# A change to a kernel

A Trainium2 kernel in raw Bass. Each change is traced through the code before it is run; then its result is given, and at the end why.

## The inputs

From the reference program:

~~~python
D_MODEL = 1024
BATCH = 1
SEQ = 512
DEPTH = 1
GRID_W = 64
CTX_LEN = 256
N_HEADS_NA = 8
HEAD_DIM_NA = 64
WIN_H = 8
WIN_W = 16
NA_QCOLS = 16
NA_KCOLS = 32
N_HEADS_MLA = 8
MLA_Q_RANK = 768
MLA_KV_RANK = 256
MLA_NOPE_DIM = 64
MLA_ROPE_DIM = 32
MLA_V_DIM = 64
D_FF = 2816
ROPE_BASE = 10000.0
RMS_EPS = 1e-6
ATTN_QBLOCK = 128
N_MOD = 9
HALF_STEP = 0.5
NA_WIDTH = N_HEADS_NA * HEAD_DIM_NA
MLA_QK_DIM = MLA_NOPE_DIM + MLA_ROPE_DIM
IN_SPLITS = (NA_WIDTH, 2 * NA_WIDTH, 3 * NA_WIDTH, 3 * NA_WIDTH + MLA_Q_RANK,
             3 * NA_WIDTH + MLA_Q_RANK + MLA_KV_RANK,
             3 * NA_WIDTH + MLA_Q_RANK + MLA_KV_RANK + MLA_ROPE_DIM)
IN_COLS = IN_SPLITS[-1] + 2 * D_MODEL
PLE_DIM = 256
ML_HEADS = 4
ML_DQK = 128
ML_DV = 256
ML_CONV = 4
ML_CHUNK = 64
SW_Q_HEADS = 16
SW_KV_HEADS = 4
SW_HEAD_DIM = 64
SW_WINDOW = 128
D_FF_2 = 4 * D_MODEL
EPS = 1e-6
ML_QK_W = ML_HEADS * ML_DQK
ML_V_W = ML_HEADS * ML_DV
SW_Q_W = SW_Q_HEADS * SW_HEAD_DIM
def setup_inputs(seed=0):
    out = dict(first_inputs(seed))
    for name, value in second_inputs(seed + 1).items():
        if name != "x":
            out[name + "_2"] = value
    return out
def setup_inputs(seed=0):
    import zlib
    import numpy as np
    out = dict(_drawn_inputs(seed))
    spreads = {}
    factors = {'norm_g': 4.601,
     'b_gate': 3.954,
     'g_q_lora': 8.0,
     'g_kv_lora': 8.0,
     'rpb': 8.0,
     'mlstm_norm_g_2': 4.099,
     'sinks_2': 36.306,
     'norm_ple_g_2': 35.088}
    for name, (base, spread) in spreads.items():
        noise = np.random.default_rng([zlib.crc32(name.encode()), seed]).standard_normal(out[name].shape)
        drawn = base * np.exp(spread * noise) if base else spread * noise
        out[name] = jnp.asarray(drawn.astype(out[name].dtype))
    for name, factor in factors.items():
        out[name] = (out[name] * factor).astype(out[name].dtype)
    return out
~~~

## The kernel

This version passes the check below. Parts that the changes do not touch are left out, as marked.

~~~python
from contextlib import ExitStack
import numpy as np
import concourse.bass as bass
from concourse import mybir
F32 = mybir.dt.float32
ALU = mybir.AluOpType
ACT = mybir.ActivationFunctionType
AX = mybir.AxisListType
P = 128
D = 1024
KC = D // P
S = 512
CTX = 256
T = S + CTX
# ... lines 15 to 22 left out
QK_D = NOPE + ROPE
# ... lines 24 to 105 left out
CONST, N_CONST = _places([("ident", P), ("ones", P), ("rot", QK_D), ("cos", S), ("sin", S), ("select", 4 * P),
# ... lines 107 to 113 left out
def build(nc, xT, cB, w_ada, params, consts, weights, rpb, pT, out):
    with ExitStack() as ctx:
        def sb(name, n):
            return ctx.enter_context(nc.sbuf_tensor(name, [P, n], F32))
        def sem(name):
            return ctx.enter_context(nc.semaphore(name))
        def view(t, at, a, b):
            return t[:, at:at + a * b].rearrange("p (a b) -> p a b", a=a)
        bank = ctx.enter_context(nc.psum_tensor("banks", [P, 8, 512], F32))
# ... lines 123 to 127 left out
        tmp_t = sb("scratch_b", 2 * T)
# ... lines 129 to 143 left out
        TMP = view(tmp_t, 0, 2, T)
        SQ5 = view(sq_t, 0, 3, S)
        TMP5 = view(tmp_t, 0, 3, S)
# ... lines 147 to 153 left out
        def par(name, i=0, n=1, rows=P):
            return prm[0:rows, PARAM[name] + i:PARAM[name] + i + n]
        def con(name, i, n, rows=P):
            return cst[0:rows, CONST[name] + i:CONST[name] + i + n]
        ident, ones = con("ident", 0, P), con("ones", 0, P)
# ... lines 159 to 175 left out
        def mla_turned(u):
            return (tmp_t if u % 4 < 2 else bias_t)[:, u % 2 * T:(u % 2 + 1) * T]
# ... lines 178 to 185 left out
        def row_sum(buffer, rows, i, p, n=1):
            if buffer < 2 and i == 0:
                return rows[:, 2 * p:2 * (p + n):2, HALF:S]
            if buffer == 2 and i == 0:
                t, at = (bias_t, 10 * HALF) if p < 2 else (bm_t, 0)
            elif buffer == 1 and i == 3:
                t, at = (sq_t, 2 * S) if p < 2 else (tmp_t, 2 * S)
# ... lines 193 to 199 left out
        SQA, SQB = sq_t[:, 0:2 * S], tmp_t[:, 0:2 * S]
# ... lines 201 to 212 left out
        landed = [sem(f"weights_landed_{i}") for i in range(RING)]
        unit_begun = sem("unit_begun")
        inputs_landed, rpb_landed, stored = sem("inputs_landed"), sem("rpb_landed"), sem("output_stored")
        consts_landed = sem("consts_landed")
        N_LOADS = 4
        dve_c = sem("dve_chain")
        def stages(count, name, *signals):
            shared = {s: sem(f"{name}_{s}") for s in signals}
            return [dict(shared, base=i * KC, turn=i) for i in range(count)]
        def st(name, *signals):
            return stages(1, name, *signals)[0]
        ada = st("ada", "c_landed", "silu", "landed0", "landed1", "landed2", "landed3", "landed4", "landed5", "pair_landed0", "pair_landed1", "done", "got")
        p_landed = sem("p_landed")
        up1 = st("up1", "done", "act", "free")
        down1, out1 = stages(2, "sublayer", "done", "free", "sq", "sq_used")
        out2 = dict(st("add", "done"), base=KC)
        n0 = st("norm_0", "sq", "sq_used", "root", "scaled", "ready")
        na, nb = (st(f"norm_{n}", "y_root", "xnew", "sq", "sq_used", "root", "scaled", "ready") for n in ("a", "b"))
        nmix, nmlp, nfin = stages(3, "norm_late", "xnew", "sq", "sq_used", "root", "ready")
        nmix["y_root"] = sem("norm_mix_y_root")
        nple = st("norm_ple", "root", "ready")
        proj = st("proj", "done", "act", "dve")
        vt = st("vt", "done", "act", "dve")
        ana = st("att_na", "s", "bias", "max", "exp", "norm", "t", "tc", "pv", "oc")
        amla = st("att_mla", "s", "max", "exp", "norm", "t", "tc", "pv", "oc")
        asw = st("att_sw", "s", "biased", "max", "exp", "norm", "t", "tc", "pv", "oc")
        lora = st("lora", "sq", "sq_used", "root", "normed")
        gen = st("mla_gen", "kr", "kr_roped", "q", "qc", "rot", "q_roped", "k", "kc", "v", "vc")
        mrg1, mrg2 = stages(2, "merge", "done", "gate", "free")
        ple = st("ple", "done", "gate", "free")
        conv = st("conv", "raw", "mixed", "ready")
        prj2 = st("proj2", "done", "act", "dve")
        gate = st("gates", "pre", "exp", "lf", "soft", "rows", "cols", "ready")
        ml = st("mlstm", "bcast", "minus_m", "diag", "e", "s", "w", "used", "acc", "floor", "num", "sq", "ssq", "root", "head")
        og = st("ogate", "done", "act", "gate", "free")
        sums, sums_c, prod = sem("weight_sums"), sem("weight_sums_chain"), sem("fast_products")
        snap, c11, took = sem("first_copied"), sem("c11_taken"), sem("products_taken")
# ... lines 250 to 255 stand in the diff
        def q_blocks(b):
            dst = QA[:, b, :].rearrange("p (j r c) -> p r j c", j=N_BLK, r=GRID_H)
            return dst, bank[:, 2 * (b % 3), :].rearrange("p (r j c) -> p r j c", r=GRID_H, j=N_BLK)
        def v_blocks(b):
            s = b % 3
            pairs = [(VA[:, b - 8, j * 256:(j + 1) * 256].rearrange("p (r w) -> p r w", w=K_COLS),
                      grid_cols(bank[:, 2 * s, :], K_START[j])) for j in range(N_BLK)]
            return pairs + [(VA[:, b - 8, N_BLK * 256:], bank[:, 2 * s + 1, 0:CTX])]
        def slot(n, at=0, k=UNIT):
            base = (n % RING) * UNIT + at
            return ring[:, base:base + k]
        def zones(v):
            return [bank[:, 3 * (v % 2) + i, 0:HALF] for i in range(3)]
        def rounds(eng, lo, hi, body):
            with eng.Fori(lo, hi) as i:
                body(i)
        @block.sync
        def _(sp):
            def claim(n, i=0):
                if n + (0 if isinstance(i, int) else RING) >= RING:
                    sp.wait_ge(unit_begun, i * RING + (n - RING + 2))
            def load(n, unit, i, floats):
                claim(n, i)
                src = weights[unit + RING * i] if isinstance(i, int) else \
                    weights[bass.ds(i * RING + unit, 1)].rearrange("o p f -> p (o f)")
                sp.dma_start(slot(n, 0, floats), src[:, 0:floats]).then_inc(landed[n % RING], 16)
            def load_pair(n, part, o, half, at, tiles):
                claim(n)
                u, step = (BASE[part] + 4 * o, 1) if half is None else (BASE[part] + 4 * o + half, 2)
                src = weights[u:BASE[part] + 4 * o + 4:step, :, at * P:(at + tiles) * P]
                dst = slot(n, 0, src.shape[0] * tiles * P).rearrange("p (u f) -> p u f", u=src.shape[0])
                sp.dma_start(dst, src.rearrange("u p f -> p u f")).then_inc(landed[n % RING], 16)
            sp.wait_ge(inputs_landed, 16 * N_LOADS)
            for name, part, first_unit, count, floats in STREAM:
                n, whole = SEQ[name], 0
                if isinstance(first_unit, tuple):
                    for o in range(count):
                        load_pair(n + o, part, o, *first_unit)
                    continue
                unit = BASE[part] + first_unit
                if count // RING >= 2:
                    whole = count // RING
                    first = 1 if n < RING else 0
                    for j in range(RING * first):
                        load(n + j, unit + j, 0, floats)
                    def body(i):
                        for j in range(RING):
                            load(n + j, unit + j, i, floats)
                    rounds(sp, first, whole, body)
                for j in range(whole * RING, count):
                    load(n + j, unit + j, 0, floats)
            for k in range(0, KC, 2):
                sp.wait_ge(nfin["ready"], nfin["base"] + k + 2)
                sp.dma_start(out.rearrange("(k p) t -> p k t", p=P)[:, k:k + 2, :],
                             H[:, k:k + 2, 0:S]).then_inc(stored, 16)
            sp.wait_ge(stored, 16 * KC // 2)
        @block.tensor
        def _(pe):
            def begin(n, i=0):
                pe.wait_ge(landed[n % RING], i * 16 + 16 * (n // RING + 1))
            def mm(o, w, r, start, stop, first=False):
                ins = nc.tensor.matmul(o, w, r, start=start, stop=stop)
                if first:
                    ins.then_inc(unit_begun, 1)
                return ins
            def sum_squares(g, k, parts, banks, count=KC):
                pe.wait_ge(g["sq"], g["base"] + k + 1)
                for (a, b, _), n in zip(parts, banks):
# ... lines 324 to 329 stand in the diff
            def swiglu_up(g, n, i, s, parts):
                begin(n, i)
                for w in range(2):
                    for k in range(KC):
                        for a, b, c in parts:
                            o = bank[:, 3 * s + w, 0:S] if c == 0 else bank[:, 3 * s + 2, w * CTX:(w + 1) * CTX]
                            last = mm(o, slot(n, (w * KC + k) * P, P), H[:, k, a:b], k == 0, k == KC - 1,
                                      w == 0 and k == 0 and c == 0)
                last.then_inc(g["done"], 1)
            def out_chunks(g, free, n, i, o0, tiles, rhs, parts, per_unit, sums=None, peel=False):
                unit = -1
                for j in range(2):
                    if not (peel):
                        pe.wait_ge(free, o0 + (g["base"] + j - 1))
                    for t in range(tiles):
                        at = j * tiles + t
                        new = at // per_unit != unit
                        unit = at // per_unit
                        if new:
                            begin(n + unit, i)
                        for a, b, c in parts:
                            last = mm(bank[:, 2 * j + c, 0:b - a], slot(n + unit, (at % per_unit) * P, P),
                                      rhs[:, t, a:b], t == 0, t == tiles - 1, new and c == 0)
                    last.then_inc(g["done"], 1)
                    if sums and sums[0] is not g and not (peel and j == 0):
                        sg, banks = sums
                        pe.wait_ge(sg["sq"], o0 + (sg["base"] + j))
                        for (a, b, _), q in zip(parts, banks):
                            last = nc.tensor.matmul(bank[:, q, 0:b - a], ones, SQ[:, 1 - j, a:b],
                                                    start=(peel and j == 1), stop=False)
                        last.then_inc(sg["sq_used"], 1)
            def fast(v, rows, buffer, totals=None, freed=None):
                n, kp = unit_of(v)
                za, zb, zc = zones(v)
# ... lines 364 to 368 left out
                def rows_raw(j, l):
                    return lambda p: rows[:, 2 * p + j, l * HALF:(l + 1) * HALF]
                def rows_total(i):
                    return lambda p: row_sum(buffer, rows, i, p)[:, 0, :]
# ... lines 373 to 421 left out
            def out_projection(g, free, name, tiles, rhs, parts, per_unit, sums):
# ... lines 423 to 431 left out
                if sg is g:
                    pe.wait_ge(sg["sq_used"], sg["base"] + KC - 1)
                    for (a, b, _), q in zip(parts, banks):
                        nc.tensor.matmul(bank[:, q, 0:b - a], ones, TMP[:, 0, a:b], start=True, stop=False)
                    pe.wait_ge(sg["sq"], sg["base"] + KC)
                    for (a, b, _), q in zip(parts, banks):
# ... lines 438 to 441 left out
            def merged(g, name, per_branch, branch_a, branch_b, rows_ready=None):
                for o in range(KC):
# ... lines 444 to 446 left out
                    for q, rows in ((0, branch_a), (1, branch_b)):
# ... lines 448 to 451 left out
                        for k in range(per_branch):
                            if rows_ready is not None and o == 0 and q == 0:
                                pe.wait_ge(rows_ready, k + 1)
                            last = mm(bank[:, 4 * s + 2 + q, :], slot(n, (KC + k) * P, P), rows[:, k, :],
# ... lines 456 to 476 left out
                                    start=True, stop=True)
                            last.then_inc(g["t"], 1)
                            turned += 1
                    if i >= 3 and (i - 3) % together == together - 1:
                        u = i - 3
                        pe.wait_ge(g["tc"], upto[u + 1])
                        out = u // per_out
                        if u % per_out == together - 1 and out >= o_banks:
                            pe.wait_ge(g["oc"], out - o_banks + 1)
                        values(u).then_inc(g["pv"], 1)
            def first_two(g, n, parts, ready):
                begin(n)
                begin(n + 1)
                for k in range(KC):
                    pe.wait_ge(ready, len(parts) * (k + 1))
                    for s in range(2):
                        for w in range(2):
                            for a, b, c in parts:
                                o = bank[:, 3 * s + w, 0:S] if c == 0 else bank[:, 3 * s + 2, w * CTX:(w + 1) * CTX]
                                last = nc.tensor.matmul(o, slot(n + s, (w * KC + k) * P, P), H[:, k, a:b],
                                                        start=k == 0 and (c == 0 or w == 0), stop=k == KC - 1,
                                                        skip_group_check=True)
                                if (k, s) in ((0, 0), (KC - 1, 1)) and w == 0 and c == 0:
                                    last.then_inc(unit_begun, 1)
                        if k == KC - 1:
                            last.then_inc(g["done"], 1)
            def up_rounds(g, name, parts, ready):
                def body(i, first=False, count=RING, f0=0):
                    if first:
                        first_two(g, SEQ[name], parts, ready)
                    for j in range(2 if first else 0, count):
                        pe.wait_ge(g["free"], RING * i + (f0 + j - 1))
                        swiglu_up(g, SEQ[name] + f0 + j, i, j % 2, parts)
                body(0, first=True)
# ... lines 511 to 521 stand in the diff
                parts = LAT if b < 4 or 12 <= b < 18 else BOTH
                if b % 2 == 0:
                    begin(n)
                if b >= 3:
                    pe.wait_ge(proj["dve"] if (b - 3) % 2 else proj["act"], (b - 3) // 2 + 1)
                m = QK_D if b == 20 else P
                for k in range(KC):
                    if b == 0:
                        pe.wait_ge(na["ready"], 2 * (k + 1))
                    w = slot(n, ((b % 2) * KC + k) * P, P) if b < 20 else slot(n, k * QK_D, QK_D)
                    for x, y, c in parts:
                        last = mm(bank[0:m, 2 * s + c, 0:y - x], w, H[:, k, x:y], k == 0, k == KC - 1,
                                  b % 2 == 0 and k == 0 and c == 0)
                last.then_inc(proj["done"], 1)
            pe.wait_ge(proj["act"], 11)
            pe.wait_ge(proj["dve"], 10)
            for v in range(10):
                if v >= 4:
                    pe.wait_ge(vt["dve"] if v % 2 else vt["act"], (v - 4) // 2 + 1)
                for c in range(4):
                    last = nc.tensor.transpose(bank[:, v % 4, c * P:(c + 1) * P], VA[:, c, v * P:(v + 1) * P], ident)
                last.then_inc(vt["done"], 1)
            pe.wait_ge(vt["act"], 5)
            pe.wait_ge(vt["dve"], 5)
            def na_scores(u):
                h, j = head_of(u)
                e = NA_D * (h % 2)
                b = NA_S[u % 4]
                q = QA[e:e + NA_D, h // 2, j * P:(j + 1) * P]
                return [lambda: nc.tensor.matmul(bank[:, b, 0:256].rearrange("p (r w) -> p r w", w=K_COLS), q,
                                                 grid_cols(KA[e:e + NA_D, h // 2, 0:S], K_START[j]), start=True, stop=True),
                        lambda: nc.tensor.matmul(bank[:, b, 256:512], q, KA[e:e + NA_D, h // 2, S:T], start=True,
                                                 stop=True)]
            for w in range(16 + 3):
# ... lines 556 to 597 left out
            nc.tensor.matmul(bank[0:QK_D, 3, :], con("rot", 0, QK_D, QK_D), KR[0:QK_D, 0:S], start=True,
                             stop=True).then_inc(gen["kr"], 1)
            for h in range(NA_HEADS):
# ... lines 601 to 611 left out
                if h >= 1:
# ... lines 613 to 615 left out
                    nc.tensor.matmul(bank[0:QK_D, 6 + (h - 1) % 2, :], con("rot", 0, QK_D, QK_D),
# ... lines 617 to 619 left out
            nc.tensor.matmul(bank[0:QK_D, 7, :], con("rot", 0, QK_D, QK_D), QM[0:QK_D, 7, :], start=True,
# ... lines 621 to 630 left out
                for k in range(KVR):
                    last = mm(bank[0:NOPE, 2 * (h % 2) + 1, 0:CTX], slot(n, (h * KVR + k) * NOPE, NOPE),
                              CKV[:, k, S:T], k == 0, k == KVR - 1)
                last.then_inc(gen["k"], 1)
            n = SEQ["ukv_v"]
            begin(n)
            for t in range(6):
                if t >= 2:
                    pe.wait_ge(gen["vc"], t - 1)
                for k in range(KVR):
                    last = mm(bank[:, 4 + t % 2, :], CKV[:, k, t * P:(t + 1) * P], slot(n, k * 512, 512),
                              k == 0, k == KVR - 1, t == 0 and k == 0)
                last.then_inc(gen["v"], 1)
            pe.wait_ge(gen["kc"], NA_HEADS)
            pe.wait_ge(gen["vc"], 6)
            pe.wait_ge(gen["q_roped"], NA_HEADS)
            def mla_scores(u):
                h, b = head_of(u)
                q = QM[0:QK_D, h, b * P:(b + 1) * P]
                nc.tensor.matmul(bank[:, 2 * (u % 2), :], q, KM[0:QK_D, h, 0:S], start=True, stop=True)
                return nc.tensor.matmul(bank[:, 2 * (u % 2) + 1, 0:CTX], q, KM[0:QK_D, h, S:T], start=True, stop=True)
            def mla_values(u):
                h, b = head_of(u - 1)
                for c in range(6):
                    for e in range(2):
                        last = nc.tensor.matmul(bank[V_D * e:V_D * (e + 1), 6 + h // 2 % 2, b * P:(b + 1) * P],
                                                VM[:, c, V_D * (h + e):V_D * (h + e + 1)],
                                                mla_turned(u - 1 + e)[:, c * P:(c + 1) * P],
                                                start=(c == 0), stop=(c == 5))
                return last
            attention(amla, NA_HEADS * 4, mla_scores,
                      lambda u: [[(PM[:, u % 3, c * P:(c + 1) * P], DIAG[:, u % 4, :]) for c in r]
                                 for r in (range(3), range(3, 6))],
                      mla_values, amla["exp"], (4, 5), 2, 8, 2)
            pe.wait_ge(amla["oc"], NA_HEADS // 2)
# ... lines 666 to 672 stand in the diff
            fast_up([V_UP2[f] for f in range(16, FF)])
# ... lines 674 to 680 stand in the diff
                    begin(n)
                if b >= 4:
                    pe.wait_ge(conv["mixed"], b - 3)
                for k in range(KC):
                    if b == 0:
                        pe.wait_ge(nmix["ready"], k + 1)
                    last = mm(bank[:, b % 4, :], slot(n, ((b % 2) * KC + k) * P, P), H[:, k, 0:S], k == 0,
                              k == KC - 1, b % 2 == 0 and k == 0)
                last.then_inc(conv["raw"], 1)
            pe.wait_ge(conv["mixed"], 8)
            for b in range(20):
                if b >= 4:
                    pe.wait_ge(prj2["dve"] if b % 2 else prj2["act"], (b - 4) // 2 + 1)
                n = SEQ["v_m"] + b // 2
                if b % 2 == 0:
                    begin(n)
                if b < 8 or b >= 18:
                    for q in range(2):
                        tt = 2 * (b % 2) + q
                        for k in range(KC):
                            last = mm(bank[:, b % 4, q * 256:(q + 1) * 256], H[:, k, tt * P:(tt + 1) * P],
                                      slot(n, k * 256, 256), k == 0, k == KC - 1, b % 2 == 0 and q == 0 and k == 0)
                else:
                    for k in range(KC):
                        last = mm(bank[:, b % 4, :], slot(n, ((b % 2) * KC + k) * P, P), H[:, k, 0:S], k == 0,
                                  k == KC - 1, b % 2 == 0 and k == 0)
                last.then_inc(prj2["done"], 1)
            n = SEQ["if_m"]
            begin(n)
            for k in range(KC):
                last = mm(bank[0:36, 6, :], slot(n, k * 36, 36), H[:, k, 0:S], k == 0, k == KC - 1, k == 0)
            last.then_inc(gate["pre"], 1)
            pe.wait_ge(prj2["act"], 10)
# ... lines 714 to 754 left out
            pe.wait_ge(gate["rows"], 1)
            for c in range(4):
                last = nc.tensor.transpose(bank[:, 7, c * 4:(c + 1) * 4], ROWS[0:4, 2, c * P:(c + 1) * P],
                                           con("ident", 0, 4, 4))
            last.then_inc(gate["cols"], 1)
            pe.wait_ge(gate["ready"], 1)
            for h in range(X_HEADS):
                if h >= 1:
                    pe.wait_ge(ml["floor"], h)
                    pe.wait_ge(ml["root"], h)
                nc.tensor.matmul(bank[:, 0, :], con("select", h * P, P, 4), ROWS[0:4, 3, :], start=True, stop=True)
                nc.tensor.matmul(bank[:, 1, :], con("select", h * P, P, 4), ROWS[0:4, 4, :], start=True,
                                 stop=True).then_inc(ml["bcast"], 1)
                for c in range(5):
                    if c < 4:
                        if 4 * h + c >= 2:
                            pe.wait_ge(ml["w"], 4 * h + c - 1)
                        nc.tensor.matmul(bank[:, 2 + c % 2, 0:S - c * P], QK[:, 4 + h, c * P:(c + 1) * P],
                                         QK[:, h, c * P:S], start=True, stop=True).then_inc(ml["s"], 1)
                    if c >= 1:
                        d = c - 1
                        pe.wait_ge(ml["w"], 4 * h + d + 1)
                        if d == 0:
                            if h == 0:
                                pe.wait_ge(og["act"], 2)
                            else:
                                pe.wait_ge(ml["num"], h)
                        for v in range(2):
                            nc.tensor.matmul(bank[:, 4 + v, d * P:S], VX[:, d, (2 * h + v) * P:(2 * h + v + 1) * P],
                                             TMP5[:, d % 2, 0:S - d * P], start=(d == 0), stop=(d == 3))
                        nc.tensor.matmul(bank[:, 6, d * P:S], ones, TMP5[:, d % 2, 0:S - d * P], start=(d == 0),
                                         stop=(d == 3)).then_inc(ml["used"], 1)
                og_chunk(OG_IN[h][0])
                for v in range(2):
                    pe.wait_ge(ml["sq"], 2 * h + v + 1)
                    last = nc.tensor.matmul(bank[:, 0, :], ones, SQ5[:, v, :], start=(v == 0), stop=(v == 1))
                last.then_inc(ml["ssq"], 1)
                for b in OG_IN[h][1:]:
                    og_chunk(b)
            pe.wait_ge(ml["root"], X_HEADS)
            pe.wait_ge(og["act"], 8)
# ... lines 796 to 801 stand in the diff
            fast_up([V_UP3[j] for j in range(8, 12)])
            fast_down(V_DOWN3[1], 1, FF + 8, TOTALS_3[2])
            fast_up([V_UP3[j] for j in range(12, 16)])
# ... lines 805 to 810 stand in the diff
                s = o % 2
                begin(n)
                if o >= 2:
                    pe.wait_ge(ple["free"], o - 1)
                for k in range(KC):
                    if o == 0:
                        pe.wait_ge(nple["ready"], nple["base"] + k + 1)
                    mm(bank[:, 2 * s, :], slot(n, k * P, P), H[:, k, 0:S], k == 0, k == KC - 1, k == 0)
                for k in range(2):
                    last = mm(bank[:, 2 * s + 1, :], slot(n, (KC + k) * P, P), PE2[:, k, :], k == 0, k == 1)
                last.then_inc(ple["done"], 1)
                if o >= 2:
                    sum_squares(nfin, o - 2, LAT, (6,)).then_inc(nfin["sq_used"], 1)
            for o in range(KC - 2, KC):
                sum_squares(nfin, o, LAT, (6,)).then_inc(nfin["sq_used"], 1)
        @block.scalar
        def _(act):
            A = nc.scalar.activation
            act.dma_start(CS, cB).then_inc(ada["c_landed"], 16)
            act.dma_start(prm[:, :], params).then_inc(inputs_landed, 16)
            act.dma_start(X[:, 0:4, :], xT[:, 0:4, :]).then_inc(inputs_landed, 16)
            act.dma_start(X[:, 4:8, :], xT[:, 4:8, :]).then_inc(inputs_landed, 16)
            act.dma_start(cst[:, 0:2 * P], consts[:, 0:2 * P]).then_inc(inputs_landed, 16)
            act.dma_start(cst[:, 2 * P:], consts[:, 2 * P:]).then_inc(consts_landed, 16)
            def norm_squares(g, width, per_chunk):
                for k in range(KC):
                    if per_chunk:
                        act.wait_ge(g["xnew"], g["base"] + per_chunk * (k + 1))
                    if k >= 2:
                        act.wait_ge(g["sq_used"], g["base"] + k - 1)
                    A(SQ[:, k % 2, 0:width], X[:, k, 0:width], ACT.Square).then_inc(g["sq"], 1)
            def root(g, parts, banks, signal, features):
                for (a, b, _), n in zip(parts, banks):
                    A(rs[:, a:b], bank[:, n, 0:b - a], ACT.Sqrt, bias=eps, scale=1.0 / features).then_inc(signal, 1)
            def norm(g, parts, shift):
                act.wait_ge(g["sq_used"], g["base"] + KC)
                root(g, parts, (6, 5), g["root"], D)
                if shift is not None:
                    for k in range(KC):
                        for c, (a, b, col) in enumerate(parts):
                            act.wait_ge(g["scaled"], len(parts) * k + c + 1)
                            if shift == 0:
                                act.wait_ge(ada["got"], k + 2)
                            A(H[:, k, a:b], H[:, k, a:b], ACT.Identity,
                              bias=MODS[:, shift * KC + k, col:col + 1]).then_inc(g["ready"], 1)
# ... lines 856 to 915 left out
            def last_down(v0, rows, g):
                for m in range(4):
                    fast_snap(v0 + m)
                    if m >= 1:
                        squares(v0, m - 1, rows, g)
                squares(v0, 3, rows, g)
            def squares(v0, m, rows, g):
# ... lines 923 to 925 left out
                A((SQA if m == 0 else SQB).rearrange("p (k t) -> p k t", k=2), rows[:, 2 * m:2 * m + 2, 0:S],
# ... lines 927 to 1081 left out
            A(ROWS[0:4, 5, :], ROWS[0:4, 5, :], ACT.Ln, bias=con("ones", 0, 1, 4)).then_inc(gate["soft"], 1)
# ... lines 1083 to 1152 left out
        def _(dve):
# ... lines 1154 to 1163 left out
            def norm(g, parts, scale, shifted):
# ... lines 1165 to 1167 left out
                for k in range(KC):
                    for a, b, col in parts:
                        V.scalar_tensor_tensor(H[:, k, a:b], X[:, k, a:b], scale(k, col), rs[:, a:b], ALU.mult,
                                               ALU.mult).then_inc(g["scaled"] if shifted else g["ready"], 1)
# ... lines 1172 to 1234 left out
            def row_sums_of(buffer, rows, groups, which):
                def raw(j, l, p, n):
                    return rows[:, 2 * p + j:2 * (p + n):2, l * HALF:(l + 1) * HALF]
                def each(i, a, b):
                    for p, n in groups(i):
                        V.tensor_tensor(row_sum(buffer, rows, i, p, n), a(p, n), b(p, n),
# ... lines 1241 to 1243 left out
                def total(i):
                    return lambda p, n: row_sum(buffer, rows, i, p, n)
# ... lines 1246 to 1260 left out
            def fast_heads(v, last22, pair=None):
                s1, u2, u3, _, _ = tmps(v % 2)
                _, zb, zc = zones(v)
# ... lines 1264 to 1295 left out
            def up2_unit(v, f):
                _, u2, u3, x22, g1 = tmps(v % 2)
# ... lines 1298 to 1307 left out
            def up3_unit(v, j):
# ... lines 1309 to 1315 left out
                rows = hr[:, t:t + 2, :]
                V.scalar_tensor_tensor(rows, rows, 0.0, rows, ALU.max, ALU.mult).then_inc(hid, 1)
# ... lines 1318 to 1325 left out
            def down_add(v, o, old1, old2, new1, new2, hidden=None, pair=None):
                _, u2, u3, x22, _ = tmps(v % 2)
# ... lines 1328 to 1363 left out
                    mark(V.tensor_tensor(SQ5[:, s, :], SQ5[:, s, :], bank[:, 4 * s + 2, :], ALU.mult))
                    dve.wait_ge(g["gate"], 2 * (g["base"] + o) + 2)
                    link(V.tensor_tensor(TMP5[:, s, :], TMP5[:, s, :], bank[:, 4 * s + 3, :], ALU.mult))
                    V.tensor_tensor(dst[:, o, :], SQ5[:, s, :], TMP5[:, s, :], ALU.add).then_inc(g["free"], 1)
            def stat_col(u, i, n=1):
                return stat[:, 16 * (u % 4) + i:16 * (u % 4) + i + n]
            def attention(g, units, maxima, normalise, per_out, together, take):
                for i in range(units + 4):
                    u = i - 4
                    if u >= 0 and u % per_out == per_out - 1:
                        dve.wait_ge(g["pv"], (u + 1) // together)
                        take(u // per_out).then_inc(g["oc"], 1)
                    if i < units:
                        dve.wait_ge(g["s"], i + 1)
                        maxima(i)
                    if 1 <= i <= units:
                        normalise(i - 1)
            dve.wait_ge(ada["silu"], 1)
            for k in range(KC):
                if k % 2 == 0:
                    dve.wait_ge(ada["landed%d" % (k // 2)], 16)
                ada_products(k, ADA_HEAD[:, KC + k, :], mods_t[:, 2 * (KC + k):2 * (KC + k) + 2])
            dve.wait_ge(ada["done"], 2 * KC)
            dve.wait_ge(inputs_landed, 16 * N_LOADS)
            ada_add(2 * KC, 2 * KC, mods_t[:, 2 * KC:4 * KC])
            dve.wait_ge(ada["got"], 1)
            link(scale_coef(SCALE1, 1, 0))
            def shift(k):
                if k % 4 == 0:
                    dve.wait_ge(ada["landed%d" % (4 + k // 4)], 16)
                ada_products(KC + k, ADA_HEAD[:, k, :], mods_t[:, 2 * k:2 * k + 2])
                dve.wait_ge(ada["done"], 2 * (KC + k) + 2)
                ada_add(2 * k, 2, mods_t[:, 2 * k:2 * k + 2])
            def scaled(k):
# ... lines 1398 to 1410 stand in the diff
                for j in range(2):
                    product(up1, 2 * i + j, j, BOTH)
                    ada_pair(2 * i + j, j, i)
            rounds(dve, 0, FF // 2, up1_dve)
            for t in range(FF, 28):
                ada_pair(t, t % 2, t // 2)
            dve.wait_ge(ada["got"], 1 + KC + 28)
            mark(gate_coef(GATE1, 2, 0.5, 1))
            mark(scale_coef(SCALE2, 4, 2))
            mark(gate_coef(GATE2, 5, 1.0, 3))
            mark(scale_coef(SCALE3, 7, 4))
            link(gate_coef(GATE3, 8, 0.5, 5))
            squares_added(down1, T)
            dve.wait_ge(down1["free"], KC)
            post_norm(na, BOTH, GATE1)
            norm(na, BOTH, modulated(SCALE2), True)
            for b in range(1, 21, 2):
                dve.wait_ge(proj["done"], b + 1)
                s = b % 3
                if b < 4:
                    dst, src = q_blocks(b)
                    V.tensor_scalar(dst, src, NA_D ** -0.5, None, ALU.mult).then_inc(proj["dve"], 1)
                elif 8 <= b < 12:
                    for dst, src in v_blocks(b):
                        ins = V.tensor_copy(dst, src)
                    ins.then_inc(proj["dve"], 1)
                elif 12 <= b < 18:
                    V.tensor_copy(CQ[:, b - 12, :], bank[:, 2 * s, :]).then_inc(proj["dve"], 1)
                else:
                    dst = (KA if b < 8 else CKV)[:, b % 4 if b < 12 else b - 18, :]
                    mark(V.tensor_copy(dst[:, 0:S], bank[:, 2 * s, :]))
                    V.tensor_copy(dst[:, S:T], bank[:, 2 * s + 1, 0:CTX]).then_inc(proj["dve"], 1)
            for v in range(1, 10, 2):
# ... lines 1444 to 1483 left out
            mark(V.tensor_tensor(TMP[0:QK_D, 1, 0:S], bank[0:QK_D, 3, :], con("sin", 0, S, QK_D), ALU.mult))
            link(V.tensor_tensor(KR[0:QK_D, 0:S], KR[0:QK_D, 0:S], con("cos", 0, S, QK_D), ALU.mult))
# ... lines 1486 to 1491 left out
            for h in range(NA_HEADS):
                dve.wait_ge(gen["rot"], h + 1)
                mark(V.tensor_tensor(TMP5[0:QK_D, h % 2, :], bank[0:QK_D, 6 + h % 2, :], con("sin", 0, S, QK_D),
                                     ALU.mult))
                link(V.tensor_tensor(QM[0:QK_D, h, :], QM[0:QK_D, h, :], con("cos", 0, S, QK_D), ALU.mult))
# ... lines 1497 to 1564 left out
            def sw_maxima(u):
# ... lines 1566 to 1568 left out
                for e in range(2):
                    ins = V.tensor_tensor_reduce(SQ5[:, u % 3, e * 256 + lo:(e + 1) * 256], bank[:, 2 * s + e, lo:256],
                                                 con("sw_mask", lo, 256 - lo), -1.0, -BIG_NEG, ALU.add, ALU.min,
# ... lines 1572 to 1599 left out
            V.tensor_tensor(ROWS[0:4, 4, :], ROWS[0:4, 3, :], ROWS[0:4, 5, :], ALU.add).then_inc(gate["rows"], 1)
            dve.wait_ge(gate["cols"], 1)
            V.tensor_copy(ACOL, bank[:, 7, 0:16].rearrange("p (c h) -> p c h", c=4)).then_inc(gate["ready"], 1)
            for h in range(X_HEADS):
                dve.wait_ge(ml["minus_m"], h + 1)
                for c in range(5):
                    if c < 4:
# ... lines 1607 to 1610 left out
                        V.tensor_tensor(SQ5[:, c % 2, 0:P], rs[:, c * P:(c + 1) * P], con("causal", 0, P),
# ... lines 1612 to 1631 left out
                                                 rs[:, 0:S], ALU.mult, ALU.mult)
                    if v == 0:
                        mark(ins)
                ins.then_inc(ml["head"], 1)
            for b in range(8):
                dve.wait_ge(og["gate"], b + 1)
                if b == 0:
                    dve.wait_ge(ml["head"], X_HEADS)
                V.tensor_tensor(YA[:, b, :], YA[:, b, :], OG[b], ALU.mult).then_inc(og["free"], 1)
            merge(mrg2, MR2)
            residual_adds(nmlp, out2["done"])
            norm(nmlp, LAT, plain("mlp_g"), False)
            XA, XB = X[:, :, 0:HALF], X[:, :, HALF:S]
            dve.wait_ge(nmlp["ready"], nmlp["base"] + KC)
            all_sums()
            first_up3((V_UP3[1] + 1) % 2)
            for i in range(4):
                for j in range(max(4 * i, 1), 4 * i + 4):
                    up3_unit(V_UP3[j], j)
                if i >= 1:
                    for m, v in enumerate(V_DOWN3[i - 1]):
                        down_add(v, 2 * m, XA, XB, XA, XB, *((FF + 4 * i + 4, last_pair(4 * i + 4, 1)) if m == 0 else ()))
            for m, v in enumerate(V_DOWN3[3]):
                down_add(v, 2 * m, XA, XB, XA, XB)
                if m >= 2:
                    add_squares(sq3, m - 1)
            norm(nple, LAT, plain("ple_g"), False)
            for o in range(KC):
                s = o % 2
                dve.wait_ge(ple["gate"], o + 1)
                V.tensor_tensor(TMP5[:, s, :], TMP5[:, s, :], bank[:, 2 * s + 1, :], ALU.mult).then_inc(ple["free"], 1)
                dve.wait_ge(ple["free"], o + 1)
                V.tensor_tensor(X[:, o, 0:S], X[:, o, 0:S], TMP5[:, s, :], ALU.add).then_inc(nfin["xnew"], 1)
# ... lines 1665 to 1670 stand in the diff
            pool.wait_ge(inputs_landed, 16 * N_LOADS)
            for k in range(0, KC, 4):
                pool.dma_start(ADA_HEAD[:, k:k + 4, :], w_ada[:, k:k + 4, :]).then_inc(ada["landed%d" % (4 + k // 4)], 16)
            def pairs(i, first=False):
                for s in range(2):
                    if not first:
                        pool.wait_ge(ada["done"], i * 8 + (4 * KC + 4 * s - 4))
                    for q in range(2):
                        m = 4 * i + 2 * KC + 2 * s + q if first else bass.ds(i * 4 + (2 * KC + 2 * s + q), 1)
                        src = w_ada[:, m, :] if first else w_ada[:, m, :].rearrange("p o d -> p (o d)")
                        pool.dma_start(ADA_PAIR[s][q], src).then_inc(ada["pair_landed%d" % s], 16)
            pairs(0, True)
            rounds(pool, 1, 14, pairs)
            pool.wait_ge(ada["done"], 2 * N_MOD * KC)
            pool.dma_start(bias_t[:, :], rpb).then_inc(rpb_landed, 16)
            pool.wait_ge(inputs_landed, 16 * N_LOADS)
            pool.wait_ge(rpb_landed, 16)
            pool.wait_ge(consts_landed, 16)
            nc.gpsimd.memset(NA_BIAS[:, :, 256:512], 0.0)
            for u in range(NA_HEADS * N_BLK):
                h, j = head_of(u)
                if u >= 2:
                    pool.wait_ge(ana["max"], u - 1)
                at = K_START[j] - Q_COLS * j + Q_COLS
                nc.gpsimd.tensor_tensor(NA_BIAS[:, u % 2, 0:256].rearrange("p (a k) -> p a k", a=8),
                                        BIAS[:, h, :, at:at + K_COLS], con("na_mask", j * K_COLS, K_COLS).unsqueeze(1)
                                        .to_broadcast([P, GRID_H, K_COLS]), ALU.add).then_inc(ana["bias"], 1)
            def weight_sums(v):
                n, kp = unit_of(v)
                a11, a12, a21, a22 = (slot(n, m * 2 * kp * P, 2 * kp * P).rearrange("p (k j c) -> p k j c", j=2, c=P)[:, :, j, :]
                                      for m in range(2) for j in range(2))
                w = [SUMS[v % 2][:, i * kp * P:(i + 1) * kp * P].rearrange("p (k c) -> p k c", c=P) for i in range(4)]
                T = nc.gpsimd.tensor_tensor
# ... lines 1704 to 1747 left out
        both = [np.concatenate([g[q * KC:(q + 1) * KC], _tiles(w)], 2) for q, w in ((0, a), (1, b))]
# ... lines 1749 to 1788 left out
def _consts():
# ... lines 1790 to 1798 left out
    cos, sin = np.ones((QK_D, S), np.float32), np.zeros((QK_D, S), np.float32)
    for axis, pos in ((0, tok // GRID_W), (1, tok % GRID_W)):
        at = NOPE + axis * 2 * half
        ang = freqs[:, None] * pos[None, :].astype(np.float32)
        for side in range(2):
            cos[at + side * half:at + (side + 1) * half] = np.cos(ang)
# ... lines 1805 to 1809 left out
    put("cos", cos)
# ... lines 1811 to 1852 left out
~~~

## The check

Each version is built for the chip and then run in the instruction-level simulator with its race detector on. The run must end, and the outputs must be finite and agree with the reference within bounds. A version can fail by a data race, a semaphore race, a deadlock, NaN or inf, wrong values, a read of memory that it has not written, or a refusal by the build. The simulator fills memory that was never written with NaN and refuses most reads of bytes that still belong to an earlier tile.

## Change 1, to the kernel above

~~~diff
--- before.py
+++ after.py
@@ -250,6 +250,7 @@
         silued, hid, hts = sem("second_gate"), sem("hidden_done"), sem("row_sums")
         first_done, first_act = sem("first_unit_done"), sem("first_unit_act")
         sq2, sq3 = stages(2, "squares", "done", "added", "used")
+        idle_rows = sem("idle_rows_set")
         block = ctx.enter_context(nc.Block())
         def grid_cols(rows, first):
             return rows.rearrange("p (r w) -> p r w", w=GRID_W)[:, :, first:first + K_COLS]
@@ -324,6 +325,9 @@
                     last = nc.tensor.matmul(bank[:, n, 0:b - a], ones, SQ[:, k % 2, a:b],
                                             start=(k == 0), stop=(k == count - 1))
                 return last
+            def turn_over(count, rows):
+                for _ in range(count):
+                    nc.tensor.matmul(bank[:, 7, :], rows[:, 0:P], rows[:, 0:S], start=True, stop=True)
             def norm_sums(g, parts):
                 for k in range(KC):
                     sum_squares(g, k, parts, (6, 5)).then_inc(g["sq_used"], 1)
@@ -511,11 +515,18 @@
                 rounds(pe, 1, FF // RING, body)
                 body(0, count=FF % RING, f0=FF // RING * RING)
                 pe.wait_ge(g["free"], FF)
+            still = con("cos", 0, S)
+            pe.wait_ge(idle_rows, 1)
+            turn_over(20, tmp_t)
             pe.wait_ge(inputs_landed, 16 * N_LOADS)
             norm_sums(n0, BOTH)
+            turn_over(8, tmp_t)
             up_rounds(up1, "up1", BOTH, n0["ready"])
             out_projection(down1, down1["free"], "down1", FF, HID, BOTH, 11, (down1, (4, 5)))
+            pe.wait_ge(consts_landed, 16)
+            turn_over(9, still)
             norm_sums(na, BOTH)
+            turn_over(7, still)
             for b in range(21):
                 n = SEQ["proj"] + b // 2
                 s = b % 3
@@ -666,7 +677,9 @@
             merged(mrg1, "merge1", 4, QA, OM)
             pe.wait_ge(mrg1["free"], KC)
             out_projection(out1, out1["free"], "out1", KC, MR1, LAT, 16, (out1, (4, 5)))
+            turn_over(6, still)
             norm_sums(nb, LAT)
+            turn_over(5, still)
             first_up(UP2[0], (V_UP2[1] + 1) % 2, nb)
             fast_up([V_UP2[f] for f in range(1, 16)], 1, TOTALS_2[0])
             fast_down(V_DOWN2[0], 0, 8, TOTALS_2[1])
@@ -674,7 +687,9 @@
             fast_down(V_DOWN2[1], 1, 16, TOTALS_2[2])
             fast_down(V_DOWN2[2], 2, 22, TOTALS_2[3])
             squares_total(sq2)
+            turn_over(5, still)
             norm_sums(nmix, LAT)
+            turn_over(4, still)
             for b in range(8):
                 n = SEQ["qk_m"] + b // 2
                 if b % 2 == 0:
@@ -796,6 +811,7 @@
             merged(mrg2, "merge2", 8, YA, QS, og["free"])
             pe.wait_ge(mrg2["free"], 2 * KC)
             out_projection(out2, nmlp["xnew"], "out2", KC, MR2, LAT, 16, (nmlp, (6,)))
+            turn_over(4, still)
             first_up(UP3[0], (V_UP3[1] + 1) % 2, nmlp)
             fast_up([V_UP3[j] for j in range(1, 8)], FF + 1, TOTALS_3[0])
             fast_down(V_DOWN3[0], 0, FF + 4, TOTALS_3[1])
@@ -805,6 +821,7 @@
             fast_down(V_DOWN3[2], 2, FF + 12, TOTALS_3[3])
             fast_down(V_DOWN3[3], 3, FF + 16, TOTALS_3[4])
             squares_total(sq3)
+            turn_over(4, still)
             pe.wait_ge(p_landed, 16)
             for o in range(KC):
                 n = SEQ["ple"] + o
@@ -1398,13 +1415,9 @@
                 for a, b, col in BOTH:
                     V.scalar_tensor_tensor(H[:, k, a:b], X[:, k, a:b], COEF[:, SCALE1, k, col:col + 1], rs[:, a:b],
                                            ALU.mult, ALU.mult).then_inc(n0["scaled"], 1)
-            shift(0)
-            shift(1)
             dve.wait_ge(n0["root"], 2)
             link(V.reciprocal(rs[:, :], rs[:, :]))
-            scaled(0)
-            scaled(1)
-            for k in range(2, KC):
+            for k in range(KC):
                 shift(k)
                 scaled(k)
             def up1_dve(i):
@@ -1665,6 +1678,7 @@
             norm(nfin, LAT, plain("final_g"), False)
         @block.gpsimd
         def _(pool):
+            nc.gpsimd.memset(tmp_t[:, 0:S], 1.0).then_inc(idle_rows, 1)
             for k in range(0, KC, 2):
                 pool.dma_start(ADA_HEAD[:, KC + k:KC + k + 2, :],
                                w_ada[:, KC + k:KC + k + 2, :]).then_inc(ada["landed%d" % (k // 2)], 16)
~~~

### Trace

1. The hunks in order.
- New semaphore `idle_rows`.
- New PE helper `turn_over(count, rows)`: matmuls into `bank[:, 7, :]`, reading `rows[:, 0:P]` and `rows[:, 0:S]`.
- PE start: `still = con("cos", 0, S)`, wait `idle_rows` >= 1, 20 turns on `tmp_t`; 8 more after `norm_sums(n0)`.
- After down1: wait `consts_landed` >= 16, 9 turns on `still`; 7 after `norm_sums(na)`.
- After out1: 6; after nb sums: 5. After `squares_total(sq2)`: 5; after nmix sums: 4. After out2: 4; after `squares_total(sq3)`: 4.
- DVE: `shift(0)` and `shift(1)` move from before the root wait into the loop, which now runs k = 0..7 as `shift(k)`, `scaled(k)`.
- Pool: memset `tmp_t[:, 0:S]` to 1.0, raising `idle_rows` by 1.

2. Legality of the operands. The stationary operand is [128, 128] fp32 in SBUF, the moving one [128, 512] in SBUF, and the output is 512 fp32, exactly one 2 KiB bank. That fits the one-bank rule in the Trainium skill's PSUM page. `start=True, stop=True` makes each a complete group, so stale written bits in bank 7 are not accumulated on. Stationary and moving operands overlap, but both are only read. Pool writes SBUF, which it may. Legal.

3. First read of `tmp_t`. `nc.gpsimd.memset(tmp_t[:, 0:S], 1.0).then_inc(idle_rows, 1)` writes columns 0..511 on all 128 partitions. The matmuls read 0..127 and 0..511, and `pe.wait_ge(idle_rows, 1)` precedes the first. The increment is attached to the memset, so it means completion. There is one incrementer, one waiter and no clear. Nothing precedes the memset on Pool, and it waits for nothing, so PE cannot hang here.

4. Can another engine write `tmp_t` during turns 1..20 or the later 8? Square chunks for n0 go to `SQ`, the other scratch. Consumers of up1 wait for `up1["done"]`, raised by `first_two` after the 8 turns in PE program order. PE matmuls complete in order, so such writers come after the turns. The remaining early writer is `ada_products`, whose elementwise destination is left out. The printed calls name only `ADA_HEAD` and `mods_t`. If its scratch were `tmp_t` or bank 7 there would be a race; the lines shown do not establish that. It remains an uncertainty.

5. Bank 7 around n0. `norm_sums` uses `(6, 5)`. `swiglu_up` and `first_two` use 3s, 3s+1 and 3s+2 for s = 0, 1: banks 0..5. ACT's root reads banks 6 and 5. The 8 turns beside that root touch another bank. No printed early reader uses bank 7.

6. The down1 region. `out_chunks` writes banks 2j+c = 0..3 and the sums use 4 and 5. The 9 turns on bank 7 meet none of these. Then na sums use 6 and 5, and the 7 turns again 7. Projections use 2*(b%3)+c, so 0..5 for b%3 = 0, 1, 2. The first printed later use of bank 7 is by attention or generation matmuls on the same PE queue, such as `bank[0:QK_D, 7, :]`, with completion in order.

7. Is `still` written everywhere? `act.dma_start(cst[:, 2 * P:], consts[:, 2 * P:]).then_inc(consts_landed, 16)` covers all partitions. In `CONST`, ident and ones take 2P columns, so cos lies after them and inside this DMA. The PE wait is for the full 16 of a single DMA. That threshold is the one which means landed. The DMA is issued early by ACT and waits on nothing PE does, so the wait cannot hang. Rows 96..127 come from the host array, and their product goes only to bank 7. No printed line writes `cst` later.

8. Merge followed by out1. For s = 1, `merged` writes banks 4s+2+q = 6 and 7, and DVE reads `bank[:, 4 * s + 3, :]` = 7. Is that read finished before the 6 turns? The add raising `g["free"]` consumes `TMP5[:, s, :]`, which the bank-7 multiply produced through `link`. PE has `pe.wait_ge(mrg1["free"], KC)`, all 8, before out1. For mrg2, base 8 and `2 * KC` = 16 give the same protection before the 4 turns. `nmlp` sums are in bank 6, so these turns leave them intact.

9. nb and the fast units. nb sums use LAT, bank 6; ACT's root reads 6 while five turns write 7. `zones(v)` gives 3*(v%2)+i, banks 0..5. Do the fast phase's square sums sit in 6 or 7? The body of `squares_total` and its ACT reader are left out. If it were 7, the turns after `squares_total(sq2)` and `squares_total(sq3)` would overwrite the total with no wait. The neighbouring printed single-bank LAT sums, `(nmlp, (6,))` and `sum_squares(nfin, ..., (6,))`, name bank 6. That makes 6 more plausible without proving it.

10. nmix and nple. After the nmix sums, four turns on 7 stand before `qk_m`, which uses b % 4 = 0..3; its root comes from bank 6. After sq3, `ple` uses 2s and 2s+1, banks 0..3, and nfin bank 6. Bank 7 has no printed reader there.

11. DVE reorder, first trips. Before: shift 0, shift 1, root wait, reciprocal, scaled 0, scaled 1. Now: root wait, reciprocal, shift 0, scaled 0, shift 1, scaled 1. Root needs ACT's squares and PE's n0 sums. Those depend on `inputs_landed` and `idle_rows`, not on a shift, so there is no cycle. At k = 0, ACT waits for `scaled` 1 and 2, then `got` >= 2: the `SCALE1` add gave 1, and shift 0 gives the second before scaled 0 starts. At k = 1 `got` >= 3 comes from shift 1.

12. Middle and last trips. At k = 4 the loop waits `landed5`; at k = 7 it issues `ada["done"]` >= 32 and then scaled 7, as before. Total `got` stays 1 + 8, and `scaled` totals 16. `n0["ready"]` reaches 16, which `first_two` needs in steps of 2. Does `scaled(0)` destroy input of `shift(1)` if `ADA_HEAD` shared room with H? The placement is unseen. The diff itself gives no such overlap, and H rows of 768 floats at the same base would stay inside already consumed 1024-float heads, 768(k+1) <= 1024(k+1). `rs` is reciprocated once, linked, before scaled 0.

13. Weighing. The printed lines show every operand written before use, every new wait met, and bank 7 quiet at each insertion. The riskiest new access is the bank-7 write after the merges, closed by `pe.wait_ge(mrg1["free"], KC)` and its mrg2 twin. The residual risk is a data race or overwritten total through the unseen `ada_products` scratch or `squares_total` bank. The forecast is a pass.

Verdict before the run: it passes the check (chance of passing: 73 in 100).

### Result

The version passed the check. It also gave the right result on a Trainium2 chip.

## Why change 1 passed

A near version failed with a data race:

~~~text
PsumBankConflict: PSUM bank conflict (core 0): DVE READ(banks) and the earlier PE WRITE(banks) both use PSUM bank 7, partitions 0-31, and nothing orders them: the earlier instruction is PE instruction #2505 and engine DVE is only synchronized with PE instructions through #2503.
Prior Instruction I-3046 :  PE Matmult out=[dt.float32@banks_set+3584:[[4096, 128], [1, 512]]] in=[dt.float32@consts_sb_set+352:[[2400, 128], [1, 512]], dt.float32@consts_sb_set+352:[[2400, 128], [1, 128]]] start_tensor_calc=True stop_tensor_calc=True tile_size=(128, 128) tile_position=(0, 0) 
[cut]
~~~

From that version to this one:

~~~diff
--- before.py
+++ after.py
@@ -676,5 +676,4 @@
             pe.wait_ge(amla["oc"], NA_HEADS // 2)
             merged(mrg1, "merge1", 4, QA, OM)
-            turn_over(2, still)
             pe.wait_ge(mrg1["free"], KC)
             out_projection(out1, out1["free"], "out1", KC, MR1, LAT, 16, (out1, (4, 5)))
@@ -811,5 +810,4 @@
             pe.wait_ge(og["act"], 8)
             merged(mrg2, "merge2", 8, YA, QS, og["free"])
-            turn_over(2, still)
             pe.wait_ge(mrg2["free"], 2 * KC)
             out_projection(out2, nmlp["xnew"], "out2", KC, MR2, LAT, 16, (nmlp, (6,)))
~~~

The place where this version could most easily break is bank 7 around the two merges. `merged` writes `bank[:, 4 * s + 2 + q, :]`, which for s = 1 and q = 1 is bank 7, and DVE reads `bank[:, 4 * s + 3, :]`, the same bank. The idle matmuls of `turn_over` also write `bank[:, 7, :]`. Here they stand after `pe.wait_ge(mrg1["free"], KC)` and `out_projection(out1, ...)`, and after the `mrg2["free"]` wait with 2 * KC = 16. By then DVE's last add has raised `free`, and `link` ties that add to the multiply that read bank 7.

The near version put `turn_over(2, still)` directly after each `merged(...)`, before those waits. Its message reports a DVE READ of bank 7, partitions 0-31, against PE Matmult I-3046, which reads `consts_sb` for both operands and writes `banks` at element 3584 = 7 * 512. DVE is ordered with PE only through #2503, while the matmul is #2505. The likely pair is the merge's DVE multiply and the second turn after a merge; the message does not name the merge. The rule, from the message and the Trainium skill's PSUM page, is that two engines may not touch one bank and quadrant at the same time unless something orders them.

The trace in hindsight. The forecast was right, and step 8 decided it: it found DVE's bank-7 read and the two `free` waits that close it. The pass settles for the simulator the doubts of steps 4, 9 and 12, which rested on left-out lines: the scratch of `ada_products`, the bank of `squares_total`, and the placement of `ADA_HEAD` against H. It shows that no conflict was reported there, not where those buffers lie. The chip run gave the right result, which shows no harm in that run.

To carry over. When filler matmuls are added to a fixed PSUM bank, list every other engine's read or write of that bank, and check that the filler stands after the wait on the completion of each earlier one, not only after the PE work that filled the bank, and that each later one waits for the filler or for PE work after it.
